# A change to a kernel

A Trainium2 kernel in raw Bass. Each change is traced through the code before it is run; then its result is given, and at the end why.

## The inputs

From the reference program:

~~~python
D_MODEL = 1024
BATCH = 1
SEQ = 512
DEPTH = 2
F32 = jnp.float32
N_MIXERS = 4
N_META = 16
EXPAND = 2
D_INNER = EXPAND * D_MODEL
RMS_EPS = 1e-6
LN_EPS = 1e-5
ROPE_THETA = 10000.0
Q_BLOCK = 128
HY_SHORT = 3
HY_EMB = 33
HY_BANDS = (HY_EMB - 1) // 2
HY_HIDDEN = 64
HY_SHORT_DECAY_PCT = 0.3
HY_LONG_DECAY_PCT = 1.5
HY_DECAY_TARGET = 1e-2
HY_FILTER_EPS = 1e-6
DA_HEAD_DIM = 64
DA_V_DIM = 2 * DA_HEAD_DIM
DA_HEADS = D_INNER // DA_V_DIM
DA_QK = DA_HEADS * 2 * DA_HEAD_DIM
DA_NORM_EPS = 1e-5
GDN_HEAD_DIM = 128
GDN_V_HEADS = D_INNER // GDN_HEAD_DIM
GDN_K_HEADS = GDN_V_HEADS // 2
GDN_QK = GDN_K_HEADS * GDN_HEAD_DIM
GDN_SHORT = 3
GDN_CHUNK = 64
CF_WIDTH = 31
N_A = (DEPTH + 3) // N_MIXERS
N_B = (DEPTH + 2) // N_MIXERS
N_C = (DEPTH + 1) // N_MIXERS
N_D = DEPTH // N_MIXERS
DEPTH_2 = 1
HEAD_DIM = 64
NEG_INF = -1e30
Q_BLOCK_2 = 64
A_HEADS = 8
IDX_HEADS = 8
IDX_DIM = 32
DSA_TOPK_MAX = 256
B_HEADS = 8
B_KV_HEADS = 2
B_GROUP = B_HEADS // B_KV_HEADS
CMP_LEN = 32
def setup_inputs(seed=0):
    out = dict(first_inputs(seed))
    for name, value in second_inputs(seed + 1).items():
        if name != "x":
            out[name + "_2"] = value
    return out
def setup_inputs(seed=0):
    import zlib
    import numpy as np
    out = dict(_drawn_inputs(seed))
    spreads = {}
    factors = {'hy_f_b1': 8.0,
     'hy_f_b2': 6.544,
     'hy_f_b3': 5.294,
     'hy_f_freq': 6.596,
     'da_subln': 3.635,
     'norm_mix_2': 4.785,
     'pe_k_2': 8.0,
     'w1_k_2': 2.672,
     'w2_k_2': 2.895,
     'pe_v_2': 3.696,
     'norm_ffn_2': 2.826,
     'b_group_2': 5.207,
     'b_expert_2': 6.355,
     'norm_final_2': 2.825}
    for name, (base, spread) in spreads.items():
        noise = np.random.default_rng([zlib.crc32(name.encode()), seed]).standard_normal(out[name].shape)
        drawn = base * np.exp(spread * noise) if base else spread * noise
        out[name] = jnp.asarray(drawn.astype(out[name].dtype))
    for name, factor in factors.items():
        out[name] = (out[name] * factor).astype(out[name].dtype)
    return out
~~~

## The kernel

This version passes the check below. Parts that the changes do not touch are left out, as marked.

~~~python
import math
import numpy as np
import concourse.bass as bass
from concourse import mybir
from contextlib import ExitStack
F32 = mybir.dt.float32
F32R = mybir.dt.float32r
I32 = mybir.dt.int32
U32 = mybir.dt.uint32
ALU = mybir.AluOpType
ACT = mybir.ActivationFunctionType
AX = mybir.AxisListType
T = 528
# ... lines 14 to 17 left out
BASE = 16512
# ... lines 19 to 31 left out
    def mark(self, name, *event):
        return self.step(name, event, 1)
    def land(self, name, *event):
        return self.step(name, event, 16)
# ... lines 36 to 46 left out
    def wait_ge(self, name, *event):
        self.until(name, self.signals.reached(name, event))
    def own(self, name):
        self.until(name, self.signals.counts.get(name, 0))
# ... lines 51 to 55 left out
    def then_inc(self, handle, by):
        return self
# ... lines 58 to 67 left out
def hi_part(e, hi, src, scale=1.0):
    return e.activation(hi, src, ACT.Copy, bias=0.0, scale=scale)
def lo_part(e, lo, src, hi):
    return e.tensor_tensor(lo, src, hi.bitcast(F32), ALU.subtract)
# ... lines 72 to 75 left out
def act(e, out, in_, func, bias=0.0, scale=1.0, accum=None):
    return e.activation(out, in_, func, bias=bias, scale=scale, accum_out=accum)
# ... lines 78 to 81 left out
def halves(x):
    return x.rearrange("p (a b) -> p a b", a=2)
# ... lines 84 to 90 left out
def build(nc, stack, I, C, out):
    S = Signals()
    mark, land = S.mark, S.land
    def sb(name, shape, dt, at):
        return nc.alloc_sbuf_tensor_at(name, shape, dt, offset=at, align_bytes=16)
    def wk(w, cols):
        return w.rearrange("(k p) c -> p k c", p=128)[:, :, cols[0]:cols[1]]
    chunks, first = [], {}
    def plan(name, *aps):
        first[name] = len(chunks)
# ... lines 101 to 170 left out
    RING = BASE
# ... lines 172 to 179 left out
    def lo_by(i):
        pool = i % 3 == 0 and i != DAO + 1
        if i == first["w1", "v"]:
            pool = False
        elif first["vgw"] <= i < first["cmp"]:
            pool = i in (first["ki"], first["ka"]) or i > first["gate", "a", 0]
        return ("w.lo.pool", i) if pool else ("w.lo.vec", i)
    def raw_of(i):
        k, c, _ = chunks[i]
# ... lines 189 to 197 left out
    def split_of(i):
        k, c, _ = chunks[i]
# ... lines 200 to 244 left out
    def scalar_weights(e, w, last):
        for i in each_chunk("scalar", min(last, EX - 1)):
            w.wait_ge(landing(i), i)
            if i >= NS and i not in ASIDE:
                w.wait_ge("w.done", next(x for x in range(i - NS, -1, -NS) if x not in ASIDE))
            if i == first["vgw"]:
                all_split(w)
            elif i == first["qi"]:
                w.wait_ge("w.done", DAO + 2)
            elif i == first["ki"]:
                w.wait_ge("dao.act", "sin", 3)
            elif i == first["ka"]:
                w.wait_ge("w.done", DAO + 7)
            if i == DAO:
                rotations_over(w)
            elif i == DAO + 1:
                w.wait_ge("da.vec", "p", 14, 2)
            elif i == DAO + 2:
                w.wait_ge("da.pe", "pv", 15)
            hi_part(e, split_of(i)[0], raw_of(i)).then_inc(*mark("w.hi", i))
    def lo_weights(e, w, engine, last):
        for i in each_chunk(engine, min(last, EX - 1)):
            if lo_by(i)[0] == f"w.lo.{engine}":
                w.wait_ge("w.hi", i)
                if i == DAO:
                    w.wait_ge("da.vec", "p", 14, 3)
                elif i == DAO + 1:
                    w.wait_ge("da.vec", "v", 15)
                hi, lo = split_of(i)
                lo_part(e, lo, raw_of(i), hi).then_inc(*mark(*lo_by(i)))
# ... lines 275 to 278 left out
    HT = at
    hT = sb("hT", [128, 8, T], F32, at)
    at += 16896
    ident = sb("ident", [128, 128], F32, at)
# ... lines 283 to 285 left out
    vec = sb("vec", [128, VECN], F32, at + 1536)
# ... lines 287 to 291 left out
    ps = stack.enter_context(nc.psum_tensor("ps", [128, 8, 512], F32))
    bank = [ps[:, i, :] for i in range(8)]
    pairs = [ps[:, 2 * i:2 * i + 2, :] for i in range(4)]
    eps6, eps5 = vec[:, 396:397], vec[:, 397:398]
    hb, mb = vec[:, 332:348], vec[:, 348:396]
# ... lines 297 to 302 left out
    col, V, VPLACE = 0, {}, []
# ... lines 304 to 306 left out
        V[name] = vec[:, col:col + n]
# ... lines 308 to 349 left out
    def tensor_inputs(e, w):
# ... lines 351 to 353 left out
        for k in range(8):
            pr = pairs[k % 3]
# ... lines 356 to 382 left out
            e.tensor_copy(vec[:, 128 * b:128 * b + n], vectors_at(b)).then_inc(*mark("in.vec", "vec"))
    def vector_biases(e, w):
        ts(e, hb, V["b_in"][:, 48:64], 0.5, None, ALU.mult).then_inc(*mark("in.vec", "hb"))
        e.tensor_tensor(mb, V["conv_w1"], V["b_in"][:, 0:48], ALU.mult).then_inc(*mark("in.vec", "mb0"))
# ... lines 387 to 414 left out
    PH = FREE
    vv = sb("vv", [128, 16, T], F32, PH)
    gg = sb("gg", [128, 16, T], F32, PH + 33792)
    PH2 = PH + 67584
# ... lines 419 to 460 left out
    ub = [sb(f"ub{i}", [128, T + 2], F32, PH2 + 6336 + 2128 * i) for i in range(4)]
    c1 = [sb(f"c1{i}", [128, T], F32, PH2 + 14848 + 2112 * i) for i in range(3)]
    x1 = [sb(f"x1{i}", [128, T], F32, PH2 + 21184 + 2112 * i) for i in range(2)]
    th = [sb(f"th{i}", [128, T], F32, PH2 + 25408 + 2112 * i) for i in range(2)]
# ... lines 465 to 469 left out
    tl_raw = sb("tl_raw", [128, 4, 256], F32, HT + 4256)
    mraw2 = sb("mraw2", [128, 4, 2, 266], F32, HT + 8352)
    w4r = sb("w4r", [128, 2, 256], F32, PH2)
# ... lines 473 to 475 left out
    def hdn_pieces(r):
        h = hid0[:, 0:530].rearrange("p (s t) -> p s t", s=2)
        for s in range(2):
            yield hdnS[r, s, 0:265], h[:, s, :]
            yield again(hdnS[r, s, :]), twice(h[:, s, :])
            yield hdnS[r, s, 274:288], hid0[:, 530:544]
    HY = []
# ... lines 483 to 488 left out
    HY_UNITS = [x for x in HY if x[0] == "unit"]
    hy_nu = {x: n for n, (_, x, _) in enumerate(HY_UNITS)}
    hy_step = {x: n for _, x, n in HY_UNITS}
    def hy_before(x, n, kinds):
        at_ = hy_nu[x] - n
        while at_ >= 0:
            if HY_UNITS[at_][1][1] in kinds:
                return HY_UNITS[at_][1]
            at_ -= n
        return None
    def pair_free(w, step):
        if step >= 4:
            kind, x, _ = HY[step - 4]
# ... lines 502 to 505 left out
    def tensor_hyena(e, w):
        for kind, x, step in HY:
            pr = pairs[step % 4]
            pair_free(w, step)
            if kind == "net":
# ... lines 511 to 514 left out
                for i in range(2):
                    t = e.matmul(pr[0:64, i, 0:265], lhsT=fw[x][:], rhs=src[:, 265 * i:265 * i + 265], start=True, stop=True)
                t.then_inc(*mark("hy.pe", "net", x))
                continue
# ... lines 519 to 522 left out
            w.wait_ge(*lo_by(n))
            for k in range(8):
                normed(w, k)
# ... lines 526 to 535 stand in the diff
            w.wait_ge("w.done", first["hy", j, s])
# ... lines 537 to 545 stand in the diff
                act(e, hid0[:, 0:530], fa[:], ACT.Sin).then_inc(*mark("hy.act", "net", x))
                if x == 2:
                    first_norm_over(w)
# ... lines 549 to 580 stand in the diff
            w.own("vec")
            e.scalar_tensor_tensor(x, y, -c, x, ALU.mult, ALU.add).then_inc(*mark("vec"))
        w.own("vec")
        if shift is not None:
            ts(e, x, x, shift, None, ALU.add).then_inc(*mark("vec"))
# ... lines 586 to 592 stand in the diff
                if x:
                    w.wait_ge("hy.act", "net", x - 1)
                ts(e, halves(fa[:]), pairs[step % 4][0:64, :, 0:265], fv[:, x:x + 1], fv[:, 3:4], ALU.add,
# ... lines 596 to 598 left out
                w.own("vec")
                if x == 0:
# ... lines 601 to 629 stand in the diff
            e.memset(u[:, 0:1], 0.0).then_inc(*mark("hy.pool", "edge"))
            e.memset(u[:, T + 1:T + 2], 0.0).then_inc(*mark("hy.pool", "edge"))
        for kind, x, step in HY:
            if kind == "net":
                continue
            j, s, h = x
            lo_weights(e, w, "pool", min(first["hy", j, s] + 1, last))
            if s == 2:
                w.wait_ge("hy.vec", "done", x)
                e.tensor_tensor(vv[:, 2 * j + h, :], c1[hy_nu[x] % 3][:], x1[h][:], ALU.mult).then_inc(*mark("hy.pool", "vv", x))
    def sync_hyena(e, w):
        last = first["hyo", 0] - 1
        for j in range(8):
# ... lines 643 to 650 left out
            if j == 5:
# ... lines 652 to 654 left out
                e.dma_start(tl_raw[:], C["tl"]).then_inc(*land("m"))
# ... lines 656 to 662 left out
    def hyena_over(w):
        w.wait_ge("hy.pool", "vv", (7, 2, 1))
        w.wait_ge("hy.vec", "done", (7, 3, 1))
        w.wait_ge("hy.act", "evicted", (7, 3, 1))
        w.wait_ge("w.done", first["hyo", 0] - 1)
    TILE, FREQ = (128, 128, 41), (128, 128, 57)
    mats_h = sb("mats_h", [128, 6, 2, 266], F32R, HN)
    mats_l = sb("mats_l", [128, 6, 2, 266], F32R, HN + 12768)
    lf = [sb(f"lf{i}", [128, 3, 5, 57], F32R, x) for i, x in enumerate((HN + 25536, PH2 + 25024))]
# ... lines 672 to 692 stand in the diff
    lb_raw = sb("lb_raw", [128, 4, 266], F32, PH2 + 12752)
    hcs = [sb(f"hc{i}", [128, 2, 256], F32, PH2 + 16832 + 2048 * i) for i in range(2)]
    rr = [sb(f"rr{i}", [128, 2, 256], F32, PH2 + 20928 + 2048 * i) for i in range(2)]
# ... lines 696 to 703 stand in the diff
        return x[:, 128 * i:128 * i + TILE[i]]
    def again(x):
        return x[..., 265:311].rearrange("p (a b) -> p a b", a=2)[:, :, 0:9]
    def twice(x):
        return x[..., 256:265].unsqueeze(1).broadcast_to([x.shape[0], 2, 9])
    def whole(m, f):
        c = slice(128 * f, 128 * f + 128)
        return [(mats_h[:, m, i, c], mats_l[:, m, i, c]) for i in range(2)], tl_x[:, m, c]
# ... lines 712 to 725 left out
        return prods[:].rearrange("p a b c -> p (a b c)")[:, 0:T] if h else sq[1][:]
    def lo_by_matrix(m):
# ... lines 728 to 745 stand in the diff
            if c < 7:
                sync_w4(e, w, c + 1)
# ... lines 748 to 752 left out
    def filters_over(w):
        w.wait_ge("cv.pe", "norm", 7)
        w.wait_ge("cv.act", "abs", 7, 2)
        w.wait_ge("cv.act", "fl", 7, 2)
        w.wait_ge("cv.vec", "fl", 7, 2)
    def vector_w4(e, w, c):
        w.wait_ge("w4", c)
        if c:
            w.wait_ge("cv.act", "w4", c - 1)
# ... lines 762 to 788 stand in the diff
        t.then_inc(*mark("cv.pe", "taps", c, step))
    def hp_free(w, c, i):
        if c or i:
            c_, i_ = (c, i - 1) if i else (c - 1, 2)
            w.wait_ge("cv.vec", "sum", c_, i_)
            w.wait_ge("cv.act", "abs0", c_, i_)
    def vector_filter(e, w, c, step):
        i, m = step // 2, step % 2
        n = TILE[i]
        ab = dec[0:n, i].rearrange("p s c -> p (s c)")
# ... lines 799 to 807 stand in the diff
        if i == 0:
            w.wait_ge("cv.act", "half", c)
            x, y = hp[0:1, 0, 0:256], hp[0:1, 1, 0:256]
            e.scalar_tensor_tensor(x, x, 0.5, y, ALU.mult, ALU.add).then_inc(*mark("cv.vec", "zero", c))
            w.wait_ge("cv.vec", "zero", c)
# ... lines 813 to 819 stand in the diff
        w.wait_ge("cv.act", "abs", c, i)
        e.tensor_tensor(ab, ab, abs0[0:n], ALU.max).then_inc(*mark("cv.vec", "ab", c, i))
    def scalar_filter(e, w, c, step):
        i, m = step // 2, step % 2
        n = TILE[i]
        w.wait_ge("cv.vec", "hp", c, step)
        if m:
            act(e, dec[0:n, i].rearrange("p s c -> p (s c)"), hp[0:n, 1, :], ACT.Abs).then_inc(*mark("cv.act", "abs", c, i))
            if i == 0:
                y = hp[0:1, 1, 0:256]
                w.wait_ge("cv.act", "abs", c, i)
                act(e, y, y, ACT.Copy, scale=0.5).then_inc(*mark("cv.act", "half", c))
            return
        if i:
            w.wait_ge("cv.vec", "ab", c, i - 1)
        elif c >= 2:
            w.wait_ge("cv.vec", "y0", c - 2, 1)
        elif c:
            w.wait_ge("cv.vec", "ab", c - 1, 2)
        else:
            w.wait_ge("hy.vec", "hdn")
        act(e, abs0[0:n], hp[0:n, 0, :], ACT.Abs).then_inc(*mark("cv.act", "abs0", c, i))
    def tensor_filter_end(e, w, c):
        w.wait_ge("cv.vec", "vT", c, 0)
        w.wait_ge("wf")
        once = wf[:, 5:6]
        for h in range(2):
            for i in range(3):
                w.wait_ge("cv.vec", "ab", c, i)
                for s in range(2):
                    t = e.matmul(vb[0][:, h:h + 1], lhsT=dec[:, i, s, 128 * h:128 * h + 128], rhs=once if i == 2 else ones[:, 0:1],
                                 start=(i == 0 and s == 0), stop=(i == 2 and s == 1))
        t.then_inc(*mark("cv.pe", "norm", c))
    def vector_filter_end(e, w, c):
        r = rn[:, 2 * c:2 * c + 2]
        w.wait_ge("cv.pe", "norm", c)
        ts(e, r, vb[0][:, 0:2], 1e-6, None, ALU.add).then_inc(*mark("cv.vec", "norm", c))
        w.wait_ge("cv.vec", "norm", c)
# ... lines 858 to 897 stand in the diff
        for i in range(3):
            hi, lo = (vTh[i], vTl[i]) if i < 2 else (vTx[0:9], vTx[0:9])
            w.wait_ge("cv.act", "vT", c, i)
# ... lines 901 to 912 stand in the diff
                w.wait_ge("cv.vec", "prod", c, z - 2)
        elif c:
            if part:
                w.wait_ge("cv.act", "d", c - 1, z)
            else:
                w.wait_ge("cv.vec", "y0", c - 1, z)
        if z == 4:
            w.wait_ge("cv.vec", "lf")
        else:
            w.wait_ge("cv.vec", "tl")
        name = "fl" if part else "vT"
        h, l, x = (flh, fll, flx) if part else (vTh, vTl, vTx)
        for slot in range(2):
            if z < 4:
                w.wait_ge(*lo_by_matrix(2 * (z // 2) + slot))
            out = b[0:FREQ[z // 2], 256 * slot:256 * slot + 256]
            terms = of_fl(z, slot) if part else of_vT(z, slot)
            for t, ((tiles, left_), kind) in enumerate(terms):
                for i in range(2):
                    w.wait_ge("cv.vec", name, c, i)
                    mm3(e, out, tiles[i], (h[i][:, kind, :], l[i][:, kind, :]), t == 0 and i == 0, False)
                w.wait_ge("cv.vec", name, c, 2)
                last = e.matmul(out, lhsT=left_, rhs=x[:, kind, :], start=False, stop=t == len(terms) - 1)
        last.then_inc(*mark("cv.pe", "freq" if part else "signal", c, z))
    def scalar_freq(e, w, c, z):
# ... lines 938 to 940 left out
        w.wait_ge("wf")
# ... lines 942 to 945 left out
        act(e, hcs[(c + z) % 2][0:n].rearrange("p a b -> p (a b)"), trans[(c + z) % 2][1][0:n, :], ACT.Copy, scale=wf[0:n, z:z + 1]).then_inc(*mark("cv.act", "hc", c, z))
    def scalar_product(e, w, c, z):
        n = FREQ[z // 2]
# ... lines 949 to 960 stand in the diff
        H, X = hcs[(c + z) % 2][0:n], trans[(c + z) % 2][0][0:n, :].rearrange("p (a b) -> p a b", a=2)
# ... lines 962 to 968 left out
        else:
            w.wait_ge("cv.vec", "mats", 1)
            w.wait_ge("cv.vec", "tl")
# ... lines 972 to 975 left out
        if c_ >= 0:
            w.wait_ge("cv.pool", "Y", c_, z_)
# ... lines 978 to 988 left out
    def tensor_back(e, w, c, h):
        bs, bd = trans[(c + 1 + h) % 2]
        cc = slice(128 * h, 128 * h + 128)
# ... lines 992 to 999 left out
    def tensor_back_end(e, w, c, h):
        bs, bd = trans[(c + 1 + h) % 2]
        cc = slice(128 * h, 128 * h + 128)
# ... lines 1003 to 1021 left out
    def vector_back(e, w, c, h):
# ... lines 1023 to 1031 left out
        e.scalar_tensor_tensor(y_s[:, 265:528], bs[:, 263:0:-1], r, y_d[:, 263:0:-1], ALU.mult, ALU.subtract).then_inc(*mark("cv.vec", "y0", c, h))
    def vector_skip(e, w, c, h):
# ... lines 1034 to 1036 left out
        e.scalar_tensor_tensor(y_s, vv[:, ch, :], V["skip"][:, ch:ch + 1], y_s, ALU.mult, ALU.add).then_inc(*mark("cv.vec", "skip", c, h))
        if c == 7:
            w.wait_ge("cv.vec", "skip", c, h)
            e.tensor_tensor(y_s, y_s, gg[:, ch, :], ALU.mult).then_inc(*mark("cv.vec", "y", c, h))
    def gpsimd_back(e, w, c, h):
        ch = 2 * c + h
        y_s = y_of(c, h)
        if c < 7:
            w.wait_ge("cv.vec", "skip", c, h)
# ... lines 1046 to 1062 stand in the diff
                tensor_freq(e, w, c, z, 1)
                if c == 0 and z == 0:
# ... lines 1065 to 1070 left out
            tensor_back(e, w, c, 1)
            tensor_back_end(e, w, c, 0)
# ... lines 1073 to 1097 stand in the diff
        hi_part(e, lb_x[:], lb_raw[:]).then_inc(*mark("cv.act", "lb"))
        for c in range(8):
# ... lines 1100 to 1114 left out
            if c < 6:
                scalar_w4(e, w, c + 2)
# ... lines 1117 to 1148 stand in the diff
            x = lf[k][32:41, :, 4]
            lo_part(e, x, lf_raw[32:41, k, :, 2], x).then_inc(*mark("cv.vec", "lf"))
        w.wait_ge("cv.act", "lb")
        lo_part(e, lb_x[32:49], lb_raw[32:49], lb_x[32:49]).then_inc(*mark("cv.vec", "lb"))
        for c in range(8):
            n = c + 1
            for z in range(5):
                if c < 7:
                    vector_filter(e, w, n, z if z < 4 else 5)
# ... lines 1158 to 1173 left out
            if c < 7:
                vector_turned(e, w, n)
                vector_larger(e, w, n, 2)
# ... lines 1177 to 1182 left out
            vector_back(e, w, c, 1)
            vector_skip(e, w, c, 1)
# ... lines 1185 to 1204 stand in the diff
        matrix(3)
        gpsimd_w4(e, w, 1)
        matrix(4)
# ... lines 1208 to 1213 stand in the diff
                    gpsimd_fold(e, w, c + 1, z)
                gpsimd_freq(e, w, c, z)
# ... lines 1216 to 1282 left out
                        tensor_sums(e, w, sqa, BLOCKS_OF[0]).then_inc(*mark("hyo.pe", "sum", 0))
# ... lines 1284 to 1508 left out
                    tensor_sums(e, w, sqa, BLOCKS_OF[1]).then_inc(*mark("hyo.pe", "sum", 1))
# ... lines 1510 to 1520 left out
            tensor_sums(e, w, sq8[:, 0], range(5)).then_inc(*mark("n1.pe", "sum"))
# ... lines 1522 to 1642 left out
    def scalar_first(e, w, s, i):
# ... lines 1644 to 1649 left out
        act(e, (QR[0], QR[1], ov)[s][:, sl], first_bank(s, i)[:, 0:half], ACT.Copy,
            scale=0.125 if s == 0 else 1.0).then_inc(*mark("da.act", "unit", 0, s, i))
# ... lines 1652 to 1805 left out
                e.scalar_tensor_tensor(zb[b][:, sl], tz[:], 1.0, zb[b][:, sl], ALU.add, ALU.mult).then_inc(*mark("da.vec", "silu", h, i))
# ... lines 1807 to 1810 left out
                e.tensor_tensor(QR[s][:, 0:width], QR[s][:, 0:width], QS[s][:, 0:width], ALU.add).then_inc(*mark("da.vec", "first", s))
# ... lines 1812 to 1820 left out
                    e.tensor_tensor(QR[s][:, 0:width], QR[s][:, 0:width], rrb[:, T - width:T], ALU.mult).then_inc(*mark("da.vec", "turned", h, s))
                else:
                    e.tensor_tensor(QR[s][:, 0:width], QR[s][:, 0:width], QS[s][:, 0:width], ALU.add).then_inc(*mark("da.vec", "turned", h, s))
# ... lines 1824 to 1967 left out
                    tensor_columns(e, sqa2, (0, 1)).then_inc(*mark("p1.pe", "sum", 0))
# ... lines 1969 to 2015 left out
                e.tensor_copy(pf[:], pi[:]).then_inc(*mark("vec"))
# ... lines 2017 to 2106 left out
    PT = {z: [sb(f"pt_{z}{k}", [128, 4, 256], F32, o) for k, o in enumerate(PT[z])] for z in "ab"}
# ... lines 2108 to 2120 left out
    ROT = {0: (qi_h[:, 0, :], qi_l[:, 0, :], 2, 1.0, None), 1: (qi_h[:, 1, :], qi_l[:, 1, :], 2, 1.0, None),
# ... lines 2122 to 2163 left out
                    tensor_columns(e, sqa2, (2, 3)).then_inc(*mark("p1.pe", "sum", 1))
# ... lines 2165 to 2184 left out
                tensor_columns(e, sq8b[:, 0], range(4)).then_inc(*mark("n2.pe", "sum"))
# ... lines 2186 to 2189 left out
    def vector_parts(e, w, rot):
        x = rotated_at[rot]
        hi, lo, tab, scale, _ = ROT[rot]
# ... lines 2193 to 2259 left out
    def vector_project(e, w, x):
# ... lines 2261 to 2271 left out
        elif x in values_at:
            e.tensor_tensor(vraw[x][:], b, rr2[:], ALU.mult).then_inc(*mark("px.vec", "left", x))
        else:
# ... lines 2275 to 2278 left out
            if ROT[rot][4]:
                hi, lo = ROT[rot][4]
                w.wait_ge("px.act", "plain", rot)
                lo_part(e, lo, r[:], hi).then_inc(*mark("px.vec", "plain", rot))
    def vector_rotated(e, w, rot):
        hi, lo = ROT[rot][0:2]
# ... lines 2285 to 2391 left out
        w.wait_ge("dao.vec", "evicted", *tile(k, z if k == 7 else None))
# ... lines 2393 to 2698 left out
        to, of = place_of(n, 0)
# ... lines 2700 to 2703 left out
        to, of = place_of(n, 1)
        w.wait_ge("at.pe", "turned", n, 1)
        place_free(w, n)
        e.tensor_copy(to, of).then_inc(*mark("at.vec", "turned", n))
# ... lines 2708 to 2966 left out
        e.tensor_reduce(l, cx[:], AX.X, ALU.add).then_inc(*mark("ns.vec", "sum", i))
# ... lines 2968 to 3131 left out
    def scalar_out2(e, w):
        nsa_over(w)
        for z in "ab":
            hi, lo, src = branch[z]
# ... lines 3136 to 3155 left out
    def vector_out2(e, w):
        nsa_over(w)
        for z in "ab":
            hi, lo, src = branch[z]
# ... lines 3160 to 3499 left out
        dst_, src = x_half(n, 0)
# ... lines 3501 to 3505 left out
        dst_, src = x_half(n, 1)
# ... lines 3507 to 3531 left out
        e.scalar_tensor_tensor(s, s, 1.0, b[:, 0:256], ALU.add, ALU.mult).then_inc(*mark("mo.vec", "silu", n))
# ... lines 3533 to 3659 left out
        e.tensor_tensor(yr[j][:, 1, :], yr[j][:, 1, :], sum_of(j), ALU.add).then_inc(*mark("fin.vec", "sum", j))
# ... lines 3661 to 3762 left out
def constants():
# ... lines 3764 to 3772 left out
    lo, hi = math.log(1e-2) / 1.5, math.log(1e-2) / 0.3
# ... lines 3774 to 3778 left out
    dec = np.zeros((8, 128, 3, 2, 256), np.float32)
    mats = np.zeros((128, 6, 2, 266), np.float32)
    tl, lb = np.zeros((128, 4, 256), np.float32), np.zeros((128, 4, 266), np.float32)
# ... lines 3782 to 3789 left out
    wf = np.full((128, 6), 2 / 1056, np.float32)
    wf[:, 5] = np.arange(128) < 9
    wf[0, 0] = 1 / 1056
# ... lines 3793 to 3843 left out
def kernel(**inputs):
# ... lines 3845 to 3847 left out
    arrays, I, C = {}, {}, {}
    for name in _USED:
        a = np.ascontiguousarray(inputs[name])
        arrays["in_" + name] = a
        I[name] = nc.dram_tensor("in_" + name, a.shape, mybir.dt.from_np(a.dtype), kind="ExternalInput").ap()
# ... lines 3853 to 3855 left out
        C[name] = nc.dram_tensor("c_" + name, a.shape, mybir.dt.from_np(a.dtype), kind="ExternalInput").ap()
# ... lines 3857 to 3860 left out
~~~

## The check

Each version is built for the chip and then run in the instruction-level simulator with its race detector on. The run must end, and the outputs must be finite and agree with the reference within bounds. A version can fail by a data race, a semaphore race, a deadlock, NaN or inf, wrong values, a read of memory that it has not written, or a refusal by the build. The simulator fills memory that was never written with NaN and refuses most reads of bytes that still belong to an earlier tile.

## Change 1, to the kernel above

~~~diff
--- before.py
+++ after.py
@@ -526,10 +526,13 @@
                 for i in range(2):
                     a, b = 264 * i, 264 * i + 264
                     t = mm3(e, pr[:, i, 0:264], (wh[:, k, c], wl[:, k, c]), (hn_h[:, k, a:b], hn_l[:, k, a:b]), k == 0, k == 7)
+                if k < 7:
+                    tensor_head(e, w, x, k)
             if h:
                 t.then_inc(*mark("w.done", n))
             else:
                 t.then_inc(*mark("hy.pe", "proj", x))
+            tensor_head(e, w, x, 7)
     def projected(w, x):
         j, s, h = x
         if h:
@@ -537,9 +540,7 @@
         else:
             w.wait_ge("hy.pe", "proj", x)
     def scalar_hyena(e, w):
-        last = first["hyo", 0] - 1
         for kind, x, step in HY:
-            pr = pairs[step % 4]
             w.wait_ge("in.vec", "mb")
             if kind == "net":
                 w.wait_ge("hy.vec", "angle", x)
@@ -549,32 +550,36 @@
                     w.wait_ge("hy.act", "net", 2)
                     for hi, src in hdn_pieces(slice(0, 64)):
                         hi_part(e, hi, src).then_inc(*mark("hy.act", "hdn"))
-                continue
-            j, s, h = x
-            c, q = 2 * j + h, 16 * s + 2 * j + h
-            scalar_weights(e, w, min(first["hy", j, s] + 1, last))
-            src = pr[:, :, 0:264]
-            u, cc = ub[hy_nu[x] % 4], c1[hy_nu[x] % 3]
-            projected(w, x)
-            was = hy_before(x, 3, (0, 1, 2, 3))
-            if was and was[1] == 2:
-                w.wait_ge("hy.pool", "vv", was)
-            elif was:
+            elif x != (7, 3, 1):
+                scalar_unit(e, w, x, step)
+                scalar_head(e, w, x)
+    def scalar_unit(e, w, x, step):
+        last = first["hyo", 0] - 1
+        j, s, h = x
+        c, q = 2 * j + h, 16 * s + 2 * j + h
+        scalar_weights(e, w, min(first["hy", j, s] + 1, last))
+        src = pairs[step % 4][:, :, 0:264]
+        u, cc = ub[hy_nu[x] % 4], c1[hy_nu[x] % 3]
+        projected(w, x)
+        was = hy_before(x, 3, (0, 1, 2, 3))
+        if was and was[1] == 2:
+            w.wait_ge("hy.pool", "vv", was)
+        elif was:
+            w.wait_ge("hy.vec", "done", was)
+        if s < 3:
+            was = hy_before(x, 4, (0, 1, 2))
+            if was:
                 w.wait_ge("hy.vec", "done", was)
-            if s < 3:
-                was = hy_before(x, 4, (0, 1, 2))
-                if was:
-                    w.wait_ge("hy.vec", "done", was)
-                else:
-                    w.wait_ge("hy.pool", "edge")
-                act(e, halves(u[:, 1:T + 1]), src, ACT.Identity, bias=V["b_in"][:, q:q + 1]).then_inc(*mark("hy.act", "u", x))
-                act(e, halves(cc[:]), src, ACT.Identity, bias=mb[:, q:q + 1],
-                    scale=V["conv_w1"][:, q:q + 1]).then_inc(*mark("hy.act", "evicted", x))
             else:
-                if j:
-                    w.wait_ge("hy.vec", "done", (j - 1, s, h))
-                act(e, halves(th[h][:]), src, ACT.Tanh, bias=hb[:, c:c + 1], scale=0.5).then_inc(*mark("hy.act", "tanh", x))
-                act(e, halves(cc[:]), src, ACT.Identity, bias=V["b_in"][:, 48 + c:49 + c]).then_inc(*mark("hy.act", "evicted", x))
+                w.wait_ge("hy.pool", "edge")
+            act(e, halves(u[:, 1:T + 1]), src, ACT.Identity, bias=V["b_in"][:, q:q + 1]).then_inc(*mark("hy.act", "u", x))
+            act(e, halves(cc[:]), src, ACT.Identity, bias=mb[:, q:q + 1],
+                scale=V["conv_w1"][:, q:q + 1]).then_inc(*mark("hy.act", "evicted", x))
+        else:
+            if j:
+                w.wait_ge("hy.vec", "done", (j - 1, s, h))
+            act(e, halves(th[h][:]), src, ACT.Tanh, bias=hb[:, c:c + 1], scale=0.5).then_inc(*mark("hy.act", "tanh", x))
+            act(e, halves(cc[:]), src, ACT.Identity, bias=V["b_in"][:, 48 + c:49 + c]).then_inc(*mark("hy.act", "evicted", x))
     def vector_wrap(e, w, x, y, shift=None):
         ts(e, y, y, -MAGIC, None, ALU.add).then_inc(*mark("vec"))
         for c in TWO_PI:
@@ -586,7 +591,6 @@
             w.own("vec")
         return ts(e, x, x, PI_LO, -PI_LO, ALU.min, ALU.max)
     def vector_hyena(e, w):
-        last = first["hyo", 0] - 1
         for kind, x, step in HY:
             if kind == "net":
                 w.wait_ge("hy.pe", "net", x)
@@ -601,29 +605,32 @@
                     e.memset(hid0[:, 530:560], 0.0).then_inc(*mark("vec"))
                     w.own("vec")
                 vector_wrap(e, w, fa[:], fb[:]).then_inc(*mark("hy.vec", "angle", x))
-                continue
-            j, s, h = x
-            c, q = 2 * j + h, 16 * s + 2 * j + h
-            if x == (5, 1, 0):
-                w.wait_ge("hy.act", "hdn")
-                for (hi, src), (lo, _) in zip(hdn_pieces(slice(0, 64)), hdn_pieces(slice(64, 128))):
-                    lo_part(e, lo, src, hi).then_inc(*mark("hy.vec", "hdn"))
-            lo_weights(e, w, "vec", min(first["hy", j, s] + 1, last))
-            u, cc = ub[hy_nu[x] % 4], c1[hy_nu[x] % 3]
-            w.wait_ge("hy.act", "evicted", x)
-            if s == 3:
-                e.scalar_tensor_tensor(cc[:], th[h][:], 1.0, cc[:], ALU.add, ALU.mult).then_inc(*mark("hy.vec", "silu", x))
-                w.wait_ge("hy.vec", "silu", x)
-                e.scalar_tensor_tensor(gg[:, c, :], gg[:, c, :], 0.5, cc[:], ALU.mult, ALU.mult).then_inc(*mark("hy.vec", "done", x))
-                continue
-            e.scalar_tensor_tensor(cc[:], u[:, 0:T], V["conv_w0"][:, q:q + 1], cc[:], ALU.mult,
-                                   ALU.add).then_inc(*mark("hy.vec", "tap", x))
-            w.wait_ge("hy.vec", "tap", x)
-            if s == 1 and j:
-                w.wait_ge("hy.pool", "vv", (j - 1, 2, h))
-            d = {0: gg[:, c, :], 1: x1[h][:], 2: cc[:]}[s]
-            e.scalar_tensor_tensor(d, u[:, 2:T + 2], V["conv_w2"][:, q:q + 1], cc[:], ALU.mult,
-                                   ALU.add).then_inc(*mark("hy.vec", "done", x))
+            elif x != (7, 3, 1):
+                vector_unit(e, w, x)
+                vector_head(e, w, x)
+    def vector_unit(e, w, x):
+        j, s, h = x
+        c, q = 2 * j + h, 16 * s + 2 * j + h
+        if x == (5, 1, 0):
+            w.wait_ge("hy.act", "hdn")
+            for (hi, src), (lo, _) in zip(hdn_pieces(slice(0, 64)), hdn_pieces(slice(64, 128))):
+                lo_part(e, lo, src, hi).then_inc(*mark("hy.vec", "hdn"))
+        lo_weights(e, w, "vec", min(first["hy", j, s] + 1, first["hyo", 0] - 1))
+        u, cc = ub[hy_nu[x] % 4], c1[hy_nu[x] % 3]
+        w.wait_ge("hy.act", "evicted", x)
+        if s == 3:
+            e.scalar_tensor_tensor(cc[:], th[h][:], 1.0, cc[:], ALU.add, ALU.mult).then_inc(*mark("hy.vec", "silu", x))
+            w.wait_ge("hy.vec", "silu", x)
+            e.scalar_tensor_tensor(gg[:, c, :], gg[:, c, :], 0.5, cc[:], ALU.mult, ALU.mult).then_inc(*mark("hy.vec", "done", x))
+            return
+        e.scalar_tensor_tensor(cc[:], u[:, 0:T], V["conv_w0"][:, q:q + 1], cc[:], ALU.mult,
+                               ALU.add).then_inc(*mark("hy.vec", "tap", x))
+        w.wait_ge("hy.vec", "tap", x)
+        if s == 1 and j:
+            w.wait_ge("hy.pool", "vv", (j - 1, 2, h))
+        d = {0: gg[:, c, :], 1: x1[h][:], 2: cc[:]}[s]
+        e.scalar_tensor_tensor(d, u[:, 2:T + 2], V["conv_w2"][:, q:q + 1], cc[:], ALU.mult,
+                               ALU.add).then_inc(*mark("hy.vec", "done", x))
     def gpsimd_hyena(e, w):
         last = first["hyo", 0] - 1
         for u in ub:
@@ -672,21 +679,22 @@
     lb_x = sb("lb_x", [128, 4, 266], F32R, HN + 28960)
     rn = sb("rn", [128, 16], F32, HN + 33216)
     wf = sb("wf", [128, 6], F32, HN + 33280)
-    fold = [sb("fold0", [128, 311], F32, PH2 + 28448), sb("fold1", [128, 311], F32, RING + 47104)]
+    fold = [sb("fold0", [128, 311], F32, PH2 + 28448), sb("fold1", [128, 311], F32, RING + 22528)]
+    fold_first = [[x[:, 0:311] for x in x1], [x[:, 0:311] for x in ub[2:4]]]
     w4h = sb("w4h", [128, 2, 256], F32R, RING)
     w4l = sb("w4l", [128, 2, 256], F32R, RING + 2048)
-    fsum = sb("fsum", [128, 3, 4, 256], F32, RING + 16384)
-    hp = sb("hp", [128, 2, 512], F32, RING + 28672)
-    w4s = sb("w4s", [128, 2, 256], F32, RING + 28672)
-    dec = sb("dec", [128, 3, 2, 256], F32, RING + 40960)
-    flh = [sb(f"fl_h{i}", [128, 4, 256], F32R, RING + x) for i, x in enumerate((8192, 12288))]
+    fsum = [sb(f"fsum{i}", [128, 4, 256], F32, RING + x) for i, x in enumerate((24576, 28672, 40960))]
+    hp = sb("hp", [128, 2, 512], F32, RING + 45056)
+    w4s_first, w4s_next = sb("w4s0", [128, 2, 256], F32, RING + 4096), sb("w4s", [128, 2, 256], F32, RING + 45056)
+    dec = sb("dec", [128, 3, 2, 256], F32, RING + 16384)
+    flh = [sb(f"fl_h{i}", [128, 4, 256], F32R, RING + x) for i, x in enumerate((49152, 53248))]
     fll = [sb(f"fl_l{i}", [128, 4, 256], F32R, RING + x) for i, x in enumerate((32768, 36864))]
-    flx = sb("fl_x", [128, 4, 256], F32R, RING + 49152)
+    flx = sb("fl_x", [128, 4, 256], F32R, RING + 12288)
     vTh = [sb(f"vT_h{i}", [128, 2, 256], F32R, RING + x) for i, x in enumerate((4096, 6144))]
-    vTl = [sb(f"vT_l{i}", [128, 2, 256], F32R, RING + x) for i, x in enumerate((53248, 55296))]
-    vTx = sb("vT_x", [128, 2, 256], F32R, HT + 4096)
+    vTl = [sb(f"vT_l{i}", [128, 2, 256], F32R, RING + x) for i, x in enumerate((8192, 10240))]
+    vTx = sb("vT_x", [128, 2, 256], F32R, HT + 4352)
     prods = sb("prods", [128, 2, 2, 256], F32, HT)
-    Y_h = sb("Y_h", [128, 5, 2, 256], F32R, HT + 6144)
+    Y_h = sb("Y_h", [128, 5, 2, 256], F32R, HT + 6400)
     tl_x = sb("tl_x", [128, 4, 256], F32R, PH2 + 4544)
     Y_l = sb("Y_l", [128, 4, 2, 256], F32R, PH2 + 8640)
     lf_raw = sb("lf_raw", [128, 2, 3, 3, 57], F32, PH2 + 8640)
@@ -696,8 +704,8 @@
     yh = sb("yh", [128, 16, T], F32R, PH)
     yl = sb("yl", [128, 16, T], F32R, PH + 33792)
     abs0, y_d = sq[0][:, 0:512], sq[0]
-    fbank, vb = bank[0], [bank[1], bank[2], bank[3]]
-    trans = [(bank[5], bank[6]), (bank[7], bank[4])]
+    vb = [bank[1], bank[2], bank[3]]
+    trans = [(bank[7], bank[6]), (bank[5], bank[4])]
     FL = {0: 0, 1: 3, 2: 2, 3: 1}
     BOTH, EVEN, ODD = range(3)
     def taken(x, i):
@@ -728,18 +736,29 @@
         return ("cv.vec", "mats", m) if m < 2 else ("cv.pool", "mats", m)
     def freq_before(c, z, n):
         return divmod(5 * c + z - n, 5)
+    HEAD = first["hy", 7, 3]
+    def w4s(c):
+        return w4s_next if c else w4s_first
+    def folds(c, h):
+        return fold if c else fold_first[h]
+    def fbank(c, step):
+        return bank[7] if c == 0 and step % 2 else bank[0]
     def sync_w4(e, w, c):
         if c:
             w.wait_ge("cv.vec", "w4", c - 1)
         for r in range(2):
             e.dma_start(w4r[64 * r:64 * r + 64], I["hy_f_w4"][0].rearrange("k (d c) -> k d c", d=2)[:, :, 256 * c:256 * c + 256]).then_inc(*land("w4", c))
     def sync_conv(e, w):
+        w.wait_ge(*lo_by(HEAD - 2))
+        e.dma_start(dec[:], C["dec"][0]).then_inc(*land("dec", 0))
+        sync_w4(e, w, 1)
+        w.wait_ge("w.done", HEAD)
+        e.dma_start(wf[:], C["wf"]).then_inc(*land("wf"))
+        w.wait_ge("cv.pe", "turned", 0, 1)
+        w.wait_ge("cv.vec", "tl")
         hyena_over(w)
-        e.dma_start(dec[:], C["dec"][0]).then_inc(*land("dec", 0))
-        e.dma_start(wf[:], C["wf"]).then_inc(*land("wf"))
         e.dma_start(lf_raw[:].rearrange("p a b c d -> p (a b c d)"), C["lf"]).then_inc(*land("left"))
         e.dma_start(lb_raw[:], C["lb"]).then_inc(*land("left"))
-        sync_w4(e, w, 1)
         for c in range(1, 8):
             w.wait_ge("cv.pe", "norm", c - 1)
             e.dma_start(dec[:], C["dec"][c]).then_inc(*land("dec", c))
@@ -762,27 +781,34 @@
             w.wait_ge("cv.pool", "w4", c - 1)
             hp_free(w, c, 0)
             w.wait_ge("cv.act", "abs", c - 1, 2)
-        e.tensor_tensor(w4s[:, 0, :], w4r[:, 0, :], w4r[:, 1, :], ALU.add).then_inc(*mark("cv.vec", "w4s", c))
-        e.tensor_tensor(w4s[:, 1, :], w4r[:, 0, :], w4r[:, 1, :], ALU.subtract).then_inc(*mark("cv.vec", "w4", c))
+        else:
+            w.wait_ge(*lo_by(HEAD - 1))
+        s = w4s(c)
+        e.tensor_tensor(s[:, 0, :], w4r[:, 0, :], w4r[:, 1, :], ALU.add).then_inc(*mark("cv.vec", "w4s", c))
+        e.tensor_tensor(s[:, 1, :], w4r[:, 0, :], w4r[:, 1, :], ALU.subtract).then_inc(*mark("cv.vec", "w4", c))
     def scalar_w4(e, w, c):
         w.wait_ge("cv.vec", "w4", c)
         if c:
             w.wait_ge("cv.pe", "taps", c - 1, 5)
-        hi_part(e, w4h[:], w4s[:]).then_inc(*mark("cv.act", "w4", c))
+        hi_part(e, w4h[:], w4s(c)[:]).then_inc(*mark("cv.act", "w4", c))
     def gpsimd_w4(e, w, c):
         w.wait_ge("cv.act", "w4", c)
-        lo_part(e, w4l[0:64], w4s[0:64], w4h[0:64]).then_inc(*mark("cv.pool", "w4", c))
+        lo_part(e, w4l[0:64], w4s(c)[0:64], w4h[0:64]).then_inc(*mark("cv.pool", "w4", c))
     def tensor_filter(e, w, c, step):
         i, m = step // 2, step % 2
         w.wait_ge("cv.act", "w4", c)
         w.wait_ge("cv.pool", "w4", c)
         w.wait_ge("hy.vec", "hdn")
-        if step:
+        if c == 0 and step < 2:
+            w.wait_ge("hy.act", "evicted", (7, 0, 1 - step))
+        elif c == 0:
+            w.wait_ge("cv.vec", "hp", c, step - 2)
+        elif step:
             w.wait_ge("cv.vec", "hp", c, step - 1)
-        elif c:
+        else:
             w.wait_ge("cv.vec", "hp", c - 1, 5)
         for s in range(2):
-            out = fbank[0:TILE[i], 256 * s:256 * s + 256]
+            out = fbank(c, step)[0:TILE[i], 256 * s:256 * s + 256]
             a = taken(hdnS[:, s, :], i)
             e.matmul(out, lhsT=a, rhs=w4h[:, m, :], start=True, stop=False)
             t = e.matmul(out, lhsT=a, rhs=w4l[:, m, :], start=False, stop=True)
@@ -799,9 +825,11 @@
         w.wait_ge("cv.pe", "taps", c, step)
         w.wait_ge("dec", c)
         hp_free(w, c, i)
+        if c == 0:
+            w.wait_ge("w.done", HEAD - 1)
         if m:
             w.wait_ge("cv.act", "abs0", c, i)
-        e.tensor_tensor(hp[0:n, m, :], fbank[0:n, :], ab, ALU.mult).then_inc(*mark("cv.vec", "hp", c, step))
+        e.tensor_tensor(hp[0:n, m, :], fbank(c, step)[0:n, :], ab, ALU.mult).then_inc(*mark("cv.vec", "hp", c, step))
     def vector_differ(e, w, c, i):
         n = TILE[i]
         w.wait_ge("cv.vec", "hp", c, 2 * i + 1)
@@ -813,7 +841,7 @@
         if c:
             w.wait_ge("cv.vec", "fl", c - 1, i)
         for z, op in ((0, ALU.add), (2, ALU.subtract)):
-            e.tensor_tensor(fsum[0:n, i, z:z + 2, :], hp[0:n, :, 0:256], hp[0:n, :, 256:512], op).then_inc(*mark("cv.vec", "sum", c, i))
+            e.tensor_tensor(fsum[i][0:n, z:z + 2, :], hp[0:n, :, 0:256], hp[0:n, :, 256:512], op).then_inc(*mark("cv.vec", "sum", c, i))
     def vector_larger(e, w, c, i):
         n = TILE[i]
         ab = dec[0:n, i].rearrange("p s c -> p (s c)")
@@ -858,40 +886,46 @@
         e.reciprocal(r, r).then_inc(*mark("cv.vec", "rnorm", c))
     def gpsimd_fold(e, w, c, h):
         v = vv[:, 2 * c + h, :]
-        if h:
+        if c == 0:
+            w.wait_ge(*(("hy.vec", "done") if h else ("hy.pool", "vv")), (7, 2, 1))
+        elif h:
             w.wait_ge("cv.pe", "turned", c, 0)
-        elif c:
+        elif c > 1:
             w.wait_ge("cv.pe", "turned", c - 1, 1)
-        for m, f in enumerate(fold):
+        for m, f in enumerate(folds(c, h)):
             e.tensor_tensor(f[:, 1:264], v[:, 1:264], v[:, 527:264:-1], ALU.subtract if m else ALU.add).then_inc(*mark("cv.pool", "folds", c, h, m))
             e.tensor_copy(f[:, 0:265:264], v[:, 0:265:264]).then_inc(*mark("cv.pool", "folds", c, h, m))
             w.wait_ge("cv.pool", "folds", c, h, m)
-            e.tensor_copy(again(f[:]), twice(f[:])).then_inc(*mark("cv.pool", "fold", c, h, m))
+            e.tensor_copy(again(f), twice(f)).then_inc(*mark("cv.pool", "fold", c, h, m))
     def tensor_turned(e, w, c, h):
         if h == 0 and c:
             for i in range(3):
                 w.wait_ge("cv.vec", "vT", c - 1, i)
             w.wait_ge("cv.vec", "norm", c - 1)
-        w.wait_ge("cv.pool", "pads")
+        if c == 0:
+            w.wait_ge("hy.act", "evicted", (7, 0, 1))
+            w.wait_ge("hy.act", "evicted", (7, 3, 0))
         for m in range(2):
             w.wait_ge("cv.pool", "fold", c, h, m)
             for i, n in enumerate(TILE):
-                t = e.transpose(vb[i][0:n, 256 * m + 128 * h:256 * m + 128 * h + 128], taken(fold[m], i), ident[:])
+                t = e.transpose(vb[i][0:n, 256 * m + 128 * h:256 * m + 128 * h + 128], taken(folds(c, h)[m], i), ident[:])
         t.then_inc(*mark("cv.pe", "turned", c, h))
     def scalar_turned(e, w, c):
         w.wait_ge("cv.pe", "turned", c, 1)
         if c:
             w.wait_ge("cv.pe", "freq", c - 1, 4)
         else:
+            w.wait_ge("cv.pool", "w4", 0)
             w.wait_ge("cv.pool", "zero", "vT")
         for i, n in enumerate(TILE):
             hi_part(e, (vTh[i] if i < 2 else vTx)[0:n], vb[i][0:n, :].rearrange("p (m c) -> p m c", m=2)).then_inc(*mark("cv.act", "vT", c, i))
     def scalar_sums(e, w, c):
         for i, n in enumerate(TILE):
             w.wait_ge("cv.vec", "sum", c, i)
-            if i == 2:
+            if c == 0:
+                w.wait_ge("w.done", HEAD)
                 w.wait_ge("cv.pool", "zero", "fl")
-            hi_part(e, (flh[i] if i < 2 else flx)[0:n], fsum[0:n, i]).then_inc(*mark("cv.act", "fl", c, i))
+            hi_part(e, (flh[i] if i < 2 else flx)[0:n], fsum[i][0:n]).then_inc(*mark("cv.act", "fl", c, i))
     def vector_turned(e, w, c):
         if c:
             w.wait_ge("cv.pe", "freq", c - 1, 4)
@@ -901,12 +935,16 @@
             src = vb[i][:, :] if i < 2 else vb[i][0:9, :]
             lo_part(e, lo[:], src.rearrange("p (m c) -> p m c", m=2), hi[:]).then_inc(*mark("cv.vec", "vT", c, i))
     def vector_sums(e, w, c, i):
-        hi, lo, src = (flh[i], fll[i], fsum[:, i]) if i < 2 else (flx[0:9], flx[0:9], fsum[0:9, i])
+        hi, lo, src = (flh[i], fll[i], fsum[i][:]) if i < 2 else (flx[0:9], flx[0:9], fsum[i][0:9])
         w.wait_ge("cv.act", "fl", c, i)
         lo_part(e, lo[:], src, hi[:]).then_inc(*mark("cv.vec", "fl", c, i))
     def tensor_freq(e, w, c, z, part):
         b = trans[(c + z) % 2][part]
-        if z >= 2:
+        if c == 0 and z < 2:
+            w.wait_ge("cv.vec", "hp", 0, 5)
+            if z:
+                w.wait_ge("hy.act", "evicted", (7, 3, 1))
+        elif z >= 2:
             if part:
                 w.wait_ge("cv.act", "hc", c, z - 2)
             else:
@@ -949,12 +987,12 @@
         w.wait_ge("cv.vec", "im", c, z)
         if c:
             w.wait_ge("cv.pe", "back", c - 1, 1)
-        elif z == 0:
+        else:
             w.wait_ge("cv.vec", "tl")
-        elif z < 4:
-            w.wait_ge("cv.pool", "mats", z + 1)
-        else:
-            w.wait_ge("cv.pool", "zero", "Y")
+            if z < 4:
+                w.wait_ge("cv.pool", "mats", (2, 3, 3, 4)[z])
+            else:
+                w.wait_ge("cv.pool", "zero", "Y")
         hi_part(e, Y_h[0:n, z], rr[(c + z) % 2][0:n]).then_inc(*mark("cv.act", "Y", c, z))
     def vector_freq(e, w, c, z):
         n = FREQ[z // 2]
@@ -1046,17 +1084,21 @@
             e.tensor_tensor(y_s, y_s, gg[:, ch, :], ALU.mult).then_inc(*mark("cv.pool", "y", c, h))
         w.wait_ge("cv.act", "y", c, h)
         lo_part(e, yl[:, ch, :], y_s, yh[:, ch, :]).then_inc(*mark("cv.pool", "yl", c, h))
+    def tensor_head(e, w, x, k):
+        if x[:2] != (7, 3):
+            return
+        steps = {(0, 4): 0, (0, 6): 1, (1, 0): 2, (1, 2): 3, (1, 4): 4, (1, 6): 5}
+        turns = {(1, 3): 0, (1, 7): 1}
+        if (x[2], k) in steps:
+            tensor_filter(e, w, 0, steps[x[2], k])
+        elif (x[2], k) in turns:
+            tensor_turned(e, w, 0, turns[x[2], k])
     def tensor_conv(e, w):
-        hyena_over(w)
-        for step in range(6):
-            tensor_filter(e, w, 0, step)
-            if step in (1, 2):
-                tensor_turned(e, w, 0, step - 1)
-            elif step == 3:
-                tensor_freq(e, w, 0, 0, 0)
+        tensor_freq(e, w, 0, 0, 0)
+        tensor_freq(e, w, 0, 1, 0)
         for c in range(8):
             for z in range(5):
-                if c or z:
+                if c or z > 1:
                     tensor_freq(e, w, c, z, 0)
                 if c < 7:
                     tensor_filter(e, w, c + 1, z if z < 4 else 5)
@@ -1073,25 +1115,34 @@
             tensor_back_end(e, w, c, 1)
             if c < 7:
                 tensor_filter_end(e, w, c + 1)
+    def scalar_head(e, w, x):
+        if x == (7, 0, 0):
+            scalar_w4(e, w, 0)
+        elif x == (7, 0, 1):
+            scalar_filter(e, w, 0, 0)
+            w.wait_ge("m")
+            w.wait_ge("hy.vec", "done", (7, 0, 1))
+            hi_part(e, tl_x[:], tl_raw[:]).then_inc(*mark("cv.act", "tl"))
+            scalar_filter(e, w, 0, 1)
+        elif x == (7, 3, 0):
+            for step in range(2, 6):
+                scalar_filter(e, w, 0, step)
+            scalar_turned(e, w, 0)
     def scalar_conv(e, w):
-        hyena_over(w)
-        scalar_w4(e, w, 0)
         def matrix(m):
-            w.wait_ge("m")
+            w.wait_ge("w.done", HEAD)
             hi_part(e, mats_h[:, m], raw_matrix(m)).then_inc(*mark("cv.act", "mats", m))
         matrix(0)
         matrix(1)
-        hi_part(e, tl_x[:], tl_raw[:]).then_inc(*mark("cv.act", "tl"))
-        for step in range(6):
-            scalar_filter(e, w, 0, step)
-            if step in (1, 3):
-                matrix(step + 1)
-                matrix(step + 2)
-            if step == 2:
-                scalar_turned(e, w, 0)
+        scalar_unit(e, w, (7, 3, 1), hy_step[7, 3, 1])
         scalar_sums(e, w, 0)
+        matrix(2)
+        matrix(3)
         scalar_w4(e, w, 1)
+        matrix(4)
+        matrix(5)
         w.wait_ge("left")
+        hyena_over(w)
         for k in range(2):
             hi_part(e, lf[k][:, :, 0:2], lf_raw[:, k, :, 0:2]).then_inc(*mark("cv.act", "lf"))
             hi_part(e, lf[k][:, :, 4], lf_raw[:, k, :, 2]).then_inc(*mark("cv.act", "lf"))
@@ -1117,32 +1168,37 @@
             scalar_back(e, w, c, 1)
             scalar_out(e, w, c, 0)
             scalar_out(e, w, c, 1)
+    def vector_head(e, w, x):
+        if x == (7, 0, 0):
+            vector_w4(e, w, 0)
+        elif x == (7, 0, 1):
+            vector_filter(e, w, 0, 0)
+            vector_filter(e, w, 0, 1)
+            w.wait_ge("cv.act", "tl")
+            lo_part(e, tl_x[32:41], tl_raw[32:41], tl_x[32:41]).then_inc(*mark("cv.vec", "tl"))
+            vector_differ(e, w, 0, 0)
+        elif x == (7, 3, 0):
+            vector_filter(e, w, 0, 2)
+            vector_larger(e, w, 0, 0)
+            vector_filter(e, w, 0, 3)
+            vector_differ(e, w, 0, 1)
+            vector_filter(e, w, 0, 4)
+            vector_larger(e, w, 0, 1)
+            vector_filter(e, w, 0, 5)
+            vector_turned(e, w, 0)
+            vector_differ(e, w, 0, 2)
     def vector_conv(e, w):
-        hyena_over(w)
         def matrix(m):
             w.wait_ge("cv.act", "mats", m)
             lo_part(e, mats_l[:, m], raw_matrix(m), mats_h[:, m]).then_inc(*mark("cv.vec", "mats", m))
-        vector_w4(e, w, 0)
         matrix(0)
-        vector_filter(e, w, 0, 0)
         matrix(1)
-        vector_filter(e, w, 0, 1)
-        w.wait_ge("cv.act", "tl")
-        lo_part(e, tl_x[32:41], tl_raw[32:41], tl_x[32:41]).then_inc(*mark("cv.vec", "tl"))
-        vector_differ(e, w, 0, 0)
-        vector_filter(e, w, 0, 2)
-        vector_larger(e, w, 0, 0)
-        vector_turned(e, w, 0)
-        vector_filter(e, w, 0, 3)
-        vector_differ(e, w, 0, 1)
-        vector_filter(e, w, 0, 4)
-        vector_larger(e, w, 0, 1)
-        vector_filter(e, w, 0, 5)
-        vector_differ(e, w, 0, 2)
-        vector_w4(e, w, 1)
         for i in range(3):
             vector_sums(e, w, 0, i)
+        vector_w4(e, w, 1)
         vector_larger(e, w, 0, 2)
+        vector_unit(e, w, (7, 3, 1))
+        hyena_over(w)
         w.wait_ge("cv.act", "lf")
         for k in range(2):
             lo_part(e, lf[k][:, :, 2:4], lf_raw[:, k, :, 0:2], lf[k][:, :, 0:2]).then_inc(*mark("cv.vec", "lf"))
@@ -1185,20 +1241,24 @@
             if c < 7:
                 vector_filter_end(e, w, n)
     def gpsimd_conv(e, w):
-        hyena_over(w)
         def matrix(m):
             w.wait_ge("cv.act", "mats", m)
             lo_part(e, mats_l[:, m], raw_matrix(m), mats_h[:, m]).then_inc(*mark("cv.pool", "mats", m))
-        for f in fold:
+        w.wait_ge("hy.pool", "vv", (7, 2, 1))
+        w.wait_ge("hy.vec", "done", (7, 2, 1))
+        w.wait_ge(*lo_by(HEAD - 2))
+        for f in (*fold_first[0], *fold_first[1], fold[1]):
             e.memset(f[:, 274:288], 0.0).then_inc(*mark("cv.pool", "pads"))
         w.wait_ge("cv.pool", "pads")
-        nil = fold[0][:, 274:275]
+        w.wait_ge(*lo_by(HEAD - 1))
+        nil = fold[1][:, 274:275]
         e.tensor_copy(w4l[:].rearrange("p a b -> p (a b)"), nil.broadcast_to([128, 512])).then_inc(*mark("cv.pool", "zero", "w4"))
         w.wait_ge("cv.pool", "zero", "w4")
         gpsimd_w4(e, w, 0)
         gpsimd_fold(e, w, 0, 0)
         gpsimd_fold(e, w, 0, 1)
         w.wait_ge("cv.vec", "tl")
+        w.wait_ge(*lo_by(HEAD))
         e.tensor_copy(vTx[:].rearrange("p a b -> p (a b)"), nil.broadcast_to([128, 512])).then_inc(*mark("cv.pool", "zero", "vT"))
         e.tensor_copy(flx[:].rearrange("p a b -> p (a b)"), nil.broadcast_to([128, 1024])).then_inc(*mark("cv.pool", "zero", "fl"))
         matrix(2)
@@ -1208,6 +1268,9 @@
         matrix(5)
         w.wait_ge("cv.pool", "mats", 5)
         e.tensor_copy(Y_h[:, 4].rearrange("p a b -> p (a b)"), nil.broadcast_to([128, 512])).then_inc(*mark("cv.pool", "zero", "Y"))
+        hyena_over(w)
+        e.memset(fold[0][:, 274:288], 0.0).then_inc(*mark("cv.pool", "pads"))
+        w.own("cv.pool")
         for c in range(8):
             for z in range(5):
                 if c < 7 and z < 2:
~~~

### Trace

**Step 1, the hunks in order.**
- `tensor_hyena` calls `tensor_head` after every k.
- `scalar_hyena` and `vector_hyena` split into `scalar_unit` and `vector_unit`. Unit (7,3,1) moves into the conv programs.
- Buffers move: `fold[1]`, `fsum`, `hp`, `w4s`, `dec`, `flh`, `flx`, `vTl`, `vTx`, `Y_h`. `fold_first` is laid over `x1` and `ub[2:4]`.
- Banks: `fbank` becomes a function (bank 0, or bank 7 on odd steps of c=0); `trans` is reordered.
- `sync_conv` loads `dec`, `w4` and `wf` earlier.
- `tensor_filter`, `vector_filter`, `gpsimd_fold`, `tensor_turned`, `scalar_turned`, `scalar_sums`, `tensor_freq` and the Y waits get c==0 cases. `tensor_turned` loses its `pads` wait.
- The heads are added, `hyena_over` comes later in all five conv programs but the tensor one, which loses it, and the pad memsets split in two.

**Step 2, ring bytes.** Offsets from RING: w4h 0, w4l 2048, vTh 4096 and 6144, vTl 8192 and 10240, flx 12288 to 16384, dec 16384 to 22528 (3·2·256·4 = 6144), fold1 22528 to 23772, fsum0 24576, fsum1 28672, fll 32768 to 40960, fsum2 40960, hp 45056 to 49152, flh 49152 to 57344. The only shared bytes are w4s0 with vTh0 and w4s_next with hp. vTh0 is written after `w.wait_ge("cv.pool", "w4", 0)`, the last reader of w4s0. `vector_w4(1)` waits `hp_free` and `abs`, so hp has been read by then.

**Step 3, are weight chunks still in those bytes?** The slot map is left out. The waits fit raw slots of 8192 bytes at 0, 8192 and 16384 holding HEAD-1, HEAD and HEAD-2, with splits of HEAD-1 at 24576 and 40960 and of HEAD at 32768 and 49152. Under that map:
- dec and fold1 wait `lo_by(HEAD - 2)`.
- w4s0 and w4h wait `lo_by(HEAD - 1)`.
- flx waits `lo_by(HEAD)`; vTl is written by Vector, which follows its own lo for HEAD and waits on vT.
- hp and fsum follow `w.wait_ge("w.done", HEAD - 1)`.
- flh follows `w.done` HEAD, and fll follows `fl`.

Nothing printed contradicts the map.

**Step 4, the HT region.** tl_raw is 4256 to 8352; mraw2 is 8352 to 16864 in pieces of 2128. vTx (4352 to 6400) is zeroed after `cv.vec tl`. For Y_h, z0 is 6400 to 8448 and touches m2; z1 reaches 10496, into m3; z2 reaches 12544, m3; z3 reaches 14592, m4; z4 reaches 16640, m5. The tuple `(2, 3, 3, 4)` matches piece for piece, and z4 waits for `zero Y`, which follows `mats 5`.

**Step 5, PH2.** Assume unit order s = 1, 2, 0, 3, as the heads imply; then (7,0,0) is number 60.
- ub[2] and ub[3] belong to 58 and 59, that is (7,2,h). The pool waits `done (7,2,1)` and `vv (7,2,1)` before touching them or x1.
- tl_x (4544 to 8640) covers ub[0] and the start of ub[1]. The scalar waits `done (7,0,1)`, their last reader.
- fold0 (28448) lies on th[1]. Its memset follows `hyena_over`.
- lf_raw and lb_raw land over ub and c1 after `turned 0,1` and `hyena_over`.
- rr overlaps x1, but a product needs `signal`, hence vT, hence both transposes.
- The bytes of `sq`, which abs0 uses, are left out.

**Step 6, HN.** mats_h overwrites the normalized input; `matrix` waits `w.done` HEAD. wf waits the same. The removed `m` wait is replaced by the one in `scalar_head` at (7,0,1), earlier on the same engine.

**Step 7, banks.** With three net steps, (7,0,0) is step 63, banks 6 and 7; (7,0,1) banks 0 and 1; (7,3,0) banks 2 and 3; (7,3,1) banks 4 and 5. Filter step 0 uses bank 0 and waits `evicted (7,0,1)`; step 1 uses bank 7 and waits `evicted (7,0,0)`. Transposes use 1, 2 and 3, and wait for (7,0,1) and (7,3,0). Frequency z=0 takes bank 7 after `hp 0,5`; z=1 takes bank 5 after `evicted (7,3,1)`. The Trainium skill's PSUM page clears has_written bits only in the addressed bank, so these inserted groups leave the open accumulation alone, in 2 and 3 during (7,3,0) and in 4 and 5 during (7,3,1).

**Step 8, does anything wait in a circle?** Scalar stops at head (7,0,1) for `hp 0,0`. That needs taps at PE (7,3,0), k=4, which need `evicted (7,0,1)` (already issued) and both w4 parts. Pool gets there once (7,2,1) is multiplied. Vector `hp 0,1` needs abs0, issued before; `cv.act tl` comes before scalar filter 1. In PE (7,3,1), k=0 needs `hp 0,0`, k=2 `hp 0,1`, k=3 `evicted (7,3,0)`, k=4 `hp 0,2`, k=6 `hp 0,3`. Each of these comes from Scalar or Vector before they require the next tap. `turned 0,1` follows `w.done` HEAD.

**Step 9, the tail.** Scalar runs matrices 0 and 1, unit (7,3,1), sums, matrices 2 and 3, w4 1, then 4 and 5. Pool follows the same order, with `gpsimd_w4(e, w, 1)` between 3 and 4. Vector sums need `fl`, which needs `zero fl`, issued on Pool before matrix 2. Vector reaches unit (7,3,1) before its `hyena_over`. `left` waits on nothing later on Scalar. No circle here.

**Step 10, a repeated event.** Pool marks `("cv.pool", "pads")` five times, waits for `("cv.pool", "pads")`, and marks a sixth after `hyena_over`. Which count does the first wait ask for? If `reached` returns the last count of the whole program, Pool waits for its own future increment and hangs. If marks rewrite the record as each program is emitted, it asks for the fifth. `reached` and `step` are left out. The second site uses `w.own("cv.pool")`, which is a current count, and PE no longer waits on `pads`. This stays open.

**Step 11, pads and reads.** `taken(f, 2)` reads columns 256 to 297. Fold writes 0 to 265, `again` writes 265 to 274 and 288 to 297, and the memset writes 274 to 288 for all four first folds. fold[1] is padded early and fold[0] before c=1. PE waits for `fold`, later than the pads on one semaphore, and Pool waited on `pads` in between, so dropping the PE wait loses nothing.

**Step 12, weighing.** The relocated buffers, banks and head order close on the printed waits. The one open risk is the repeated `pads` event, a possible deadlock that depends on unseen code. The riskiest new access is the Scalar write of `tl_x` over ub[0] and ub[1], closed by `w.wait_ge("hy.vec", "done", (7, 0, 1))`. A pass is the likelier forecast.

Verdict before the run: it passes the check (chance of passing: 71 in 100).

### Result

The version passed the check.

## Why change 1 passed

A near version read memory that it had not written, or went out of bounds:

~~~text
RuntimeError: Attempt to read data for sbuf tensor vT_x_133 (id: 90) accessed memory that's potentially conflicting with
  - tl_raw_102 (line 95, 
~~~

From that version to this one (the hunks that bear on the fault; 5 others are left out):

~~~diff
--- before.py
+++ after.py
@@ -917,5 +917,5 @@
         else:
             w.wait_ge("cv.pool", "w4", 0)
-            w.wait_ge("cv.vec", "tl")
+            w.wait_ge("cv.pool", "zero", "vT")
         for i, n in enumerate(TILE):
             hi_part(e, (vTh[i] if i < 2 else vTx)[0:n], vb[i][0:n, :].rearrange("p (m c) -> p m c", m=2)).then_inc(*mark("cv.act", "vT", c, i))
@@ -1253,5 +1256,10 @@
         w.wait_ge("cv.pool", "zero", "w4")
         gpsimd_w4(e, w, 0)
+        gpsimd_fold(e, w, 0, 0)
         gpsimd_fold(e, w, 0, 1)
+        w.wait_ge("cv.vec", "tl")
+        w.wait_ge(*lo_by(HEAD))
+        e.tensor_copy(vTx[:].rearrange("p a b -> p (a b)"), nil.broadcast_to([128, 512])).then_inc(*mark("cv.pool", "zero", "vT"))
+        e.tensor_copy(flx[:].rearrange("p a b -> p (a b)"), nil.broadcast_to([128, 1024])).then_inc(*mark("cv.pool", "zero", "fl"))
         matrix(2)
         matrix(3)
~~~

The easiest break is in `vTx`. `scalar_turned` writes it only on `[0:n]`, and `TILE` gives n = 41 for the last tile. `tensor_freq` then multiplies with `rhs=x[:, kind, :]`, all 128 partitions, against `tl_x[:, m, c]`, also 128. Partitions 41 to 127 therefore need a writer. `vTx` spans HT + 4352 to 6400, inside `tl_raw` at HT + 4256 to 8352, so those rows otherwise still belong to `tl_raw`.

The line that keeps it right is `e.tensor_copy(vTx[:].rearrange("p a b -> p (a b)"), nil.broadcast_to([128, 512]))`. It is issued after `w.wait_ge("cv.vec", "tl")`, so `tl_raw` has been read. In `scalar_turned`, `w.wait_ge("cv.pool", "zero", "vT")` puts the 41 real rows after the zeros.

The near version had neither line in the hunks shown: where the scalar now waits for the fill it waited for `("cv.vec", "tl")`, after its wait for `w4`, and Pool issued no fill at this place; the 5 hunks left out are not printed. Its message names a read of `vT_x` that conflicts with `tl_raw`, the pair expected; that the reader is the frequency matmul is likely, as the message names no instruction. The deciding rule, that most reads of bytes that still belong to an earlier tile are refused, comes from the check, and the message shows it for this read. The 41-against-128 mismatch comes from the code.

On a chip. No chip run of this version is shown, and a pass in the simulator leaves that open.

The trace in hindsight. Step 4 came closest, with `vTx (4352 to 6400) is zeroed after cv.vec tl`, and its byte ranges recount correctly. It treats the fill only as a new write over `tl_raw`. No step says that 41 written rows meet a 128-row read, or that Scalar must follow the fill, so the central risk was closed only in part, and step 12 named `tl_x` as riskiest instead. Step 3 rested on a guessed slot map, step 5 on an assumed unit order, and step 10 on the unseen `reached` and `step`. The pass settles that the first `pads` wait does not hang; it shows no fault from the slot map or unit order without confirming either.

To carry over. When a tile that is written on fewer partitions than a matmul reads is moved over another tile's bytes, check that a full-height fill follows the old tile's last reader and precedes the partial write.
